# A change to a kernel

A Trainium2 kernel in Tile for eight cores. Each change is traced through the code before it is run; then its result is given, and at the end why.

## The inputs

From the reference program:

~~~python
D_MODEL = 2048
BATCH = 1
SEQ = 512
DEPTH = 1
CHUNK = 64
N_META = 16
SSM_WIDTH = D_MODEL // 2
SSM_GROUP = 16
SSM_GROUPS = SSM_WIDTH // SSM_GROUP
SSM_STATE = 64
SB_WIDTH = D_MODEL // 2
SB_HEADS = 8
SB_HEAD_DIM = SB_WIDTH // SB_HEADS
Q_BLOCK = 128
IN_WIDTH = 2 * SSM_WIDTH + 4 * SB_WIDTH
DEEPNORM_ALPHA = (2.0 * DEPTH) ** 0.25
DEEPNORM_BETA = (8.0 * DEPTH) ** -0.25
LN_EPS = 1e-5
DT_MIN = 1e-3
DT_MAX = 1e-1
kernel_name = "hybrid_s5_stickbreaking_gated_deepnorm"
~~~

The reference program's inputs, by name, type and shape, before any split over the cores:

~~~text
x: bfloat16 [1, 512, 2048]
meta_tokens: bfloat16 [16, 2048]
w_in: bfloat16 [1, 2048, 6144]
ssm_lambda_re: bfloat16 [1, 64, 64]
ssm_lambda_im: bfloat16 [1, 64, 64]
ssm_log_dt: bfloat16 [1, 64]
ssm_b_re: bfloat16 [1, 64, 64, 16]
ssm_b_im: bfloat16 [1, 64, 64, 16]
ssm_c_re: bfloat16 [1, 64, 16, 64]
ssm_c_im: bfloat16 [1, 64, 16, 64]
ssm_d: bfloat16 [1, 64, 16]
w_glu: bfloat16 [1, 1024, 2048]
b_glu: bfloat16 [1, 2048]
w_branch_ssm: bfloat16 [1, 1024, 2048]
w_branch_sb: bfloat16 [1, 1024, 2048]
w_gate: bfloat16 [1, 2048, 4096]
b_gate: bfloat16 [1, 4096]
w_out: bfloat16 [1, 2048, 2048]
ln_gain: bfloat16 [1, 2048]
ln_bias: bfloat16 [1, 2048]
~~~

## The kernel

This version passes the check below. Parts that the changes do not touch are left out, as marked.

~~~python
import math
import concourse.bass as bass
from concourse import mybir
from concourse.replica_groups import CoreAddress, get_dma_mask_from_physical, logical_to_physical_core_id
BF = mybir.dt.bfloat16
F32 = mybir.dt.float32
AF = mybir.ActivationFunctionType
OP = mybir.AluOpType
ALL = ("core_a", "core_b", "hbm")
ALPHA = 2.0 ** 0.25
EPS = 1e-5
TWO_PI = 2.0 * math.pi
C1 = 6.28125
C2 = TWO_PI - C1
MAGIC = 12582912.0
PI_SAFE = 3.1415925
NCH = 65
def input_shard_spec():
    return {
        "x": (None, None, ALL),
        "meta_tokens": (None, ALL),
        "ssm_lambda_re": (None, ALL, None),
        "ssm_lambda_im": (None, ALL, None),
        "ssm_log_dt": (None, ALL),
        "ssm_b_re": (None, ALL, None, None),
        "ssm_b_im": (None, ALL, None, None),
        "ssm_c_re": (None, ALL, None, None),
        "ssm_c_im": (None, ALL, None, None),
# ... lines 29 to 35 left out
def route_to_rank0(arm):
    rank = arm.logical % 8
    phys = [logical_to_physical_core_id(arm.logical - rank + r, arm.node_id_4) for r in range(8)]
    masks = [get_dma_mask_from_physical(p, phys[0]) for p in phys]
    dst = CoreAddress.from_physical(phys[0])
    return rank, dst.pnc, dst.rid, masks
def kernel(tc, ins, outs):
    nc = tc.nc
    x = ins["x"]
    out = outs[0]
    w_in = ins["w_in"]
    V, S, G, PE, SP = nc.vector, nc.scalar, nc.gpsimd, nc.tensor, nc.sync
    groups = [list(range(8))]
    with (
        tc.sbuf_pool(name="wt", bufs=1) as wt,
        tc.sbuf_pool(name="ac", bufs=1) as ac,
        tc.sbuf_pool(name="tm", bufs=2) as tm,
        tc.psum_pool(name="mm", bufs=4) as mm,
        tc.psum_pool(name="aux", bufs=3) as aux,
        tc.psum_pool(name="px", bufs=1) as px,
    ):
        z_all = ac.tile([128, 8, 512], BF, name="z_all")
        s_all = ac.tile([128, 8, 512], BF, name="s_all")
        o_all = ac.tile([128, 8, 512], BF, name="o_all")
        xT = ac.tile([128, 8, 2, 528], BF, name="xT")
# ... lines 61 to 64 left out
        if True:
            sem_of = {id(t): s for t, s in zip(shared, cc.sems)}
            def allgather(dst, src):
                s = sem_of[id(dst)]
                inc = cc.remote_dma_broadcast_einops(dst[:], src, remote_sem=s, repeat="R p f -> S p R f")
                cc.wait_inc(s, inc, acquire=[dst[:]])
            xc = ac.tile([128, 4, 256], BF, name="xc")
            xv = x[0].rearrange("(t p) d -> p t d", p=128)
            S.dma_start(out=xc[:, 0:2, :], in_=xv[:, 0:2, :])
            SP.dma_start(out=xc[:, 2:4, :], in_=xv[:, 2:4, :])
            pid = nc.partition_id()
            ms = tc.manual_schedule(engines={mybir.EngineType.DVE, mybir.EngineType.Pool, mybir.EngineType.PE, mybir.EngineType.Activation, mybir.EngineType.SP})
            ms.__enter__()
            pp_guard = tc.sbuf_pool(name="pp", bufs=1)
            pp = pp_guard.__enter__()
            zero = ac.tile([128, 528], BF, name="zero")
            V.memset(zero[:], 0.0)
            ident = ac.tile([128, 128], BF, name="ident")
# ... lines 83 to 87 left out
            swp = ac.tile([128, 128], BF, name="swp")
            V.tensor_copy(swp[:, 0:64], ident[:, 64:128])
            V.tensor_copy(swp[:, 64:128], ident[:, 0:64])
            sgn = ac.tile([128, 1], F32, name="sgn")
            V.memset(sgn[0:64], 1.0)
            V.memset(sgn[64:128], -1.0)
            blk = pp.tile([128, 8, 16], BF, name="blk")
            G.memset(blk[:], 1.0)
            G.affine_select(
                out=blk[:], in_=blk[:], compare_op=OP.is_ge, fill=0.0, base=0, pattern=[[-16, 8], [0, 16]],
                channel_multiplier=1,
            )
            G.affine_select(
                out=blk[:], in_=blk[:], compare_op=OP.is_ge, fill=0.0, base=15, pattern=[[16, 8], [0, 16]],
                channel_multiplier=-1,
            )
            emask = [ac.tile([128, 1], F32, name=f"emask{e}") for e in range(2)]
            for e in range(2):
                V.tensor_reduce(
                    out=emask[e][:], in_=blk[:].rearrange("p (q e) c -> p q e c", e=2)[:, :, e, 0:1],
                    axis=mybir.AxisListType.XY, op=OP.max,
                )
            nio = ac.tile([128, NCH], F32, name="nio")
            G.iota(nio[:], pattern=[[1, NCH]], base=0, channel_multiplier=0, allow_small_or_imprecise_dtypes=True)
            mt_sb = ac.tile([16, 256], BF, name="mt_sb")
            w6 = [(pp if i in (0, 2, 3) else wt).tile([128, 16, 128], BF, name=f"w6_{i}") for i in range(6)]
            def load_w6(i, c):
                return SP.dma_start(
                    out=w6[i][:].rearrange("p (r c) n -> p r c n", c=2)[:, :, c, :],
                    in_=w_in[0, :, bass.ds(pid * 128 + i * 1024, 128)].rearrange(
                        "(r c p) n -> p r c n", p=128, c=2
                    )[:, :, c, :],
                )
            nat = pp.tile([16, 128], BF, name="nat")
            natb = pp.tile([7, 128], BF, name="natb")
            ldt = ac.tile([128, 8], BF, name="ldt")
            bs1 = pp.tile([128, 8, 16], BF, name="bs1")
            cn1 = pp.tile([128, 128], BF, name="cn1")
            cn2 = pp.tile([128, 128], BF, name="cn2")
            cr = ins["ssm_c_re"][0].rearrange("g c p -> (g c) p")
            ci = ins["ssm_c_im"][0].rearrange("g c p -> (g c) p")
            wg = wt.tile([128, 16, 2, 256], BF, name="wg")
            def load_wg(i, c):
                SP.dma_start(
                    out=wg[:].rearrange("p (r c) i n -> p r c i n", c=2)[:, :, c, i, :],
                    in_=ins["w_gate"][0, :, bass.ds(pid * 256 + i * 2048, 256)].rearrange(
                        "(r c p) n -> p r c n", p=128, c=2
                    )[:, :, c, :],
                )
            S.dma_start(out=nat[0:8, 0:64], in_=ins["ssm_lambda_re"][0])
            S.dma_start(out=nat[8:16, 0:64], in_=ins["ssm_lambda_im"][0])
            S.dma_start(out=ldt[:], in_=ins["ssm_log_dt"][0].partition_broadcast(128))
            S.dma_start(out=mt_sb[:], in_=ins["meta_tokens"][:, :])
            load_wg(0, 0)
            SP.dma_start(out=cn1[:, 0:64], in_=cr)
            SP.dma_start(out=cn1[:, 64:128], in_=ci)
            wl = wt.tile([128, 8, 2, 128], BF, name="wl")
            wbb = wt.tile([128, 8, 256], BF, name="wbb")
            wbs = wt.tile([128, 8, 256], BF, name="wbs")
            wo = wt.tile([128, 16, 256], BF, name="wo")
            gain = ac.tile([128, 256], BF, name="gain")
            beta = ac.tile([128, 256], BF, name="beta")
            def load_rest():
                for i in (2, 3, 4, 5, 1):
                    load_w6(i, 0)
                    load_w6(i, 1)
                for i in range(2):
                    SP.dma_start(
                        out=wl[:, :, i, :],
                        in_=ins["w_glu"][0, :, bass.ds(pid * 128 + i * 1024, 128)].rearrange("(k p) c -> p k c", p=128),
                    )
                load_wg(1, 0)
                load_wg(1, 1)
                SP.dma_start(out=wbb[:], in_=ins["w_branch_sb"][0].rearrange("(k p) c -> p k c", p=128))
                SP.dma_start(out=wbs[:], in_=ins["w_branch_ssm"][0].rearrange("(k p) c -> p k c", p=128))
                SP.dma_start(out=wo[:], in_=ins["w_out"][0].rearrange("(k p) c -> p k c", p=128))
                SP.dma_start(out=gain[:], in_=ins["ln_gain"][0].partition_broadcast(128))
                SP.dma_start(out=beta[:], in_=ins["ln_bias"][0].partition_broadcast(128))
            mine = ac.tile([128, 2, 528], BF, name="mine")
            warm = aux.tile([128, 512], F32, name="aux", tag="aux")
            def warm_up(n):
                for _ in range(n):
                    PE.matmul(warm[:], lhsT=zero[:, 0:128], rhs=zero[:, 0:512], start=True, stop=True)
            pu = [mm.tile([128, 512], F32, name="mm", tag="mm") for _ in range(2)]
            WT = [ac.tile([128, 8, 128], BF, name=f"WT{e}") for e in range(2)]
            CP = ac.tile([128, 8, 8, 32], BF, name="CP")
            MT = ac.tile([128, 8, 128], BF, name="MT")
            COS = ac.tile([128, 8, NCH], F32, name="COS")
            SSIN = ac.tile([128, 8, NCH], F32, name="SSIN")
            RD = ac.tile([128, 8, NCH], F32, name="RD")
            W = pp.tile([128, 8, 128], BF, name="W")
            X1b = pp.tile([128, 128], BF, name="X1b")
            CW = pp.tile([128, 8, 128], BF, name="CW")
            par = ac.tile([128, 16], F32, name="par")
            bia = ac.tile([128, 7], F32, name="bia")
            hbias = ac.tile([128, 5], F32, name="hbias")
            def small(name, n=8):
                return ac.tile([128, n], F32, name=name)
            ra = pp.tile([128, 8, NCH], F32, name="ra")
            ka = pp.tile([128, 8, NCH], F32, name="ka")
            hpi = ac.tile([128, 1], F32, name="hpi")
            V.memset(hpi[:], math.pi / 2)
            def prep():
                pt = aux.tile([128, 24], BF, name="aux", tag="aux")
                PE.transpose(pt[:, 0:16], nat[:], ident[0:16, 0:16])
                V.tensor_copy(par[:], pt[:, 0:16])
                LR, LI = par[:, 0:8], par[:, 8:16]
                DT = small("DT")
                S.activation(DT[:], ldt[:], AF.Exp)
                yield
                xl = small("xl")
                th = small("th")
# ... lines 200 to 218 left out
                V.scalar_tensor_tensor(kt[:], rth[:], -1.0, rth[:], OP.mult, OP.max)
                yield
                sn = small("sn")
                cs = small("cs")
                S.activation(cs[:], kt[:], AF.Sin, scale=-1.0, bias=hpi[:])
                S.activation(sn[:], rth[:], AF.Sin)
                p8 = small("p8")
                k8 = small("k8")
                PR = ac.tile([128, 9, 8], F32, name="PR")
                PI = ac.tile([128, 9, 8], F32, name="PI")
# ... lines 229 to 231 left out
                V.tensor_scalar(k8[:], k8[:], -MAGIC, None, OP.add)
                V.scalar_tensor_tensor(p8[:], rth[:], 8.0 / TWO_PI, k8[:], OP.mult, OP.subtract)
                G.tensor_tensor(
                    ra[:], p8[:].unsqueeze(2).to_broadcast([128, 8, NCH]),
# ... lines 236 to 238 left out
                G.tensor_scalar(ka[:], ka[:], -MAGIC, None, OP.add)
                G.tensor_tensor(ra[:], ra[:], ka[:], OP.subtract)
                S.activation(SSIN[0:64], ra[0:64], AF.Sin, scale=2.0 * PI_SAFE)
                S.activation(SSIN[64:128], ra[64:128], AF.Sin, scale=-2.0 * PI_SAFE)
                S.activation(ka[:], ra[:], AF.Abs)
                S.activation(COS[:], ka[:], AF.Sin, scale=-TWO_PI, bias=hpi[:])
                yield
                V.tensor_tensor(PR[:, 1, :], mag[:], cs[:], OP.mult)
                V.tensor_tensor(PI[:, 1, :], mag[:], sn[:], OP.mult)
# ... lines 248 to 250 left out
                w4 = ac.tile([128, 4, 8], F32, name="w4")
                ft = [
# ... lines 253 to 257 left out
                    lambda: V.tensor_tensor(fr[:], w4[:, 2, :], w4[:, 0, :], OP.add),
                    lambda: V.tensor_tensor(fi[:], w4[:, 1, :], w4[:, 3, :], OP.subtract),
                    lambda: V.tensor_tensor(fr[:], fr[:], den[:], OP.mult),
                    lambda: V.tensor_tensor(fi[:], fi[:], den[:], OP.mult),
                ]
                tq = [ac.tile([128, 4, 8], F32, name=f"tq{i}") for i in range(4)]
                for m in (1, 2, 4):
# ... lines 265 to 269 left out
                    for f_ in ft[:2]:
                        f_()
                    V.tensor_tensor(PR[:, m + 1 : 2 * m + 1, :], tq[0][:, 0:m, :], tq[1][:, 0:m, :], OP.subtract)
                    V.tensor_tensor(PI[:, m + 1 : 2 * m + 1, :], tq[2][:, 0:m, :], tq[3][:, 0:m, :], OP.add)
                    for f_ in ft[2:3]:
                        f_()
                    ft = ft[3:]
                yield
                V.tensor_copy(cn2[:, 0:64], cn1[:, 64:128])
                V.tensor_copy(cn2[:, 64:128], cn1[:, 0:64])
                pc = aux.tile([128, 2, 128], BF, name="aux", tag="aux")
                PE.transpose(pc[:, 0, :], cn1[:], ident[:])
                PE.transpose(pc[:, 1, :], cn2[:], ident[:])
                pbs = aux.tile([128, 8, 16], F32, name="aux", tag="aux")
                PE.matmul(pbs[:], lhsT=swp[:], rhs=bs1[:], start=True, stop=True)
                Y1 = pp.tile([128, 8, 16], F32, name="Y1")
                Y2 = pp.tile([128, 8, 16], F32, name="Y2")
                V.tensor_scalar(Y1[:].rearrange("p g c -> p (g c)"), pc[:, 0, :], sgn[:], None, OP.mult)
                V.tensor_scalar(Y2[:].rearrange("p g c -> p (g c)"), pc[:, 1, :], -1.0, None, OP.mult)
                ca = pp.tile([128, 8, 9, 16], F32, name="ca")
                cb = pp.tile([128, 8, 9, 16], F32, name="cb")
# ... lines 291 to 299 left out
                bs2 = pp.tile([128, 8, 16], F32, name="bs2")
                V.tensor_scalar(bs2[:], pbs[:], sgn[:], -1.0, OP.mult, OP.mult)
                X1 = ac.tile([128, 8, 16], F32, name="X1")
                X2 = pp.tile([128, 8, 16], F32, name="X2")
                xt = [pp.tile([128, 8, 16], F32, name=f"xt{i}") for i in range(2)]
                fr_b = fr[:].unsqueeze(2).to_broadcast([128, 8, 16])
                fi_b = fi[:].unsqueeze(2).to_broadcast([128, 8, 16])
                V.tensor_tensor(X1[:], bs1[:], fr_b, OP.mult)
                V.tensor_tensor(xt[0][:], bs2[:], fi_b, OP.mult)
                V.tensor_tensor(X2[:], bs2[:], fr_b, OP.mult)
                V.tensor_tensor(xt[1][:], bs1[:], fi_b, OP.mult)
                V.tensor_tensor(X1[:], X1[:], xt[0][:], OP.add)
                V.tensor_tensor(X2[:], X2[:], xt[1][:], OP.subtract)
                wa = pp.tile([128, 8, 8, 16], F32, name="wa")
                wb = pp.tile([128, 8, 8, 16], F32, name="wb")
# ... lines 315 to 324 left out
                V.tensor_copy(X1b[:], X1[:].rearrange("p g c -> p (g c)"))
                yield
                V.tensor_copy(RD[:], r8[:].unsqueeze(2).to_broadcast([128, 8, NCH]))
                V.memset(RD[:, :, 0:1], 0.0)
                V.tensor_tensor(
                    CW[:].rearrange("p g (k c) -> p g k c", c=16), ca[:, :, 0:8, :], cb[:, :, 0:8, :], OP.add
                )
                yield
                for e in range(2):
                    G.tensor_tensor(
# ... lines 335 to 339 left out
            def own_transposed(i):
                c, a, b = xpiece[i]
                pxt = aux.tile([128, 256], BF, name="aux", tag="aux")
                for t in range(2):
                    PE.transpose(
                        pxt[:, t * 128 : 128 + t * 128], xc[:, 2 * (i % 2) + t, c * 128 : (c + 1) * 128], ident[:]
                    )
                return mine[:, c, a:b], pxt[:]
            def send_own(k, dst, src):
                s = cc.sems[len(shared) + k]
                inc = cc.remote_dma_broadcast_einops(dst, src, remote_sem=s, repeat=SEND[len(src.shape)])
                cc.wait_inc(s, inc, acquire=[dst])
            SEND = {2: "R p f -> S p R f", 3: "R p c f -> S p R c f"}
            def send_piece(i):
                c, a, b = xpiece[i]
                send_own(i, xT[:, :, c, a:b], mine[:, c, a:b])
            def partial(p, wslice, c, h, r0=0, r1=8):
                t0, n = (0, 512) if h is None else (256 * h, 256)
                for r in range(r0, r1):
                    PE.matmul(
                        p[:, t0 : t0 + n], lhsT=wslice(2 * r + c), rhs=xT[:, r, c, 16 + t0 : 16 + t0 + n],
                        start=(c == 0 and not h and r == 0), stop=(c == 1 and h != 0 and r == 7),
                        skip_group_check=True,
                    )
            wide = ((0, 272), (272, 528))
            def partial_wide(ps, wslice, c):
                for r in range(8):
                    for p, (a, b) in zip(ps, wide):
                        PE.matmul(
                            p[:, 0 : b - a], lhsT=wslice(2 * r + c), rhs=xT[:, r, c, a:b],
                            start=c == 0 and r == 0, stop=c == 1 and r == 7,
                        )
            u_sb = ac.tile([128, 528], BF, name="u_sb")
            q_sb = ac.tile([128, 512], BF, name="q_sb")
            k_sb = ac.tile([128, 528], BF, name="k_sb")
            gt = [[ac.tile([128, 512], F32, name=f"gt0{h}") for h in range(2)], [None, None]]
            def wu(k):
                return w6[0][:, k, :]
            def wgate(i, h):
                return lambda k: wg[:, k, i, h * 128 : (h + 1) * 128]
            def hold(ins_, after):
                tc.add_manual_dep(
                    ins_.ins, after.ins.name,
                    mybir.DependencyInfo(mybir.DependencyClass.Sync, mybir.DependencyReason.DATA),
                    reason="loads stay behind the exchange",
                )
            warm_up(5)
            own0 = V.tensor_copy(*own_transposed(0))
            send_piece(0)
            V.tensor_copy(*own_transposed(1))
            send_piece(1)
            hold(load_w6(0, 0), own0)
            V.tensor_copy(nat[0:16, 64:128], nat[0:16, 0:64])
            S.activation(*own_transposed(2), AF.Copy)
            send_piece(2)
            load_wg(0, 1)
            SP.dma_start(out=bs1[0:64], in_=ins["ssm_b_re"][0].rearrange("g p c -> p g c"))
            SP.dma_start(out=bs1[64:128], in_=ins["ssm_b_im"][0].rearrange("g p c -> p g c"))
            SP.dma_start(
                out=natb[0:2, :],
                in_=ins["b_glu"].rearrange("o (i c) -> (o i) c", i=2)[:, bass.ds(pid * 128, 128)],
            )
            for i in range(2):
                SP.dma_start(
                    out=natb[2 + 2 * i : 4 + 2 * i, :],
                    in_=ins["b_gate"][0, bass.ds(pid * 256 + i * 2048, 256)].rearrange("(h p) -> h p", p=128),
                )
            SP.dma_start(out=natb[6:7, :], in_=ins["ssm_d"].rearrange("o g c -> o (g c)"))
            load_w6(0, 1)
            load_rest()
            steps = prep()
            next(steps)
            warm_up(3)
            next(steps)
            S.activation(*own_transposed(3), AF.Copy)
            pmt = aux.tile([128, 2, 16], BF, name="aux", tag="aux")
            for c in range(2):
                PE.transpose(pmt[:, c, :], mt_sb[:, c * 128 : (c + 1) * 128], ident[0:16, 0:16])
            S.activation(mine[:, :, 0:16], pmt[:], AF.Copy)
            send_piece(3)
            send_own(4, xT[:, :, :, 0:16], mine[:, :, 0:16])
            warm_up(4)
            G.memset(CP[:], 0.0)
            next(steps)
            next(steps)
            pg0 = [mm.tile([128, 512], F32, name="mm", tag="mm") for h in range(2)]
            for tk in range(2):
                for h in range(2):
                    partial(pg0[h], wgate(0, h), 0, tk)
            for tk in range(2):
                o = 16 * (1 - tk)
                for r in range(8):
                    PE.matmul(
                        pu[tk][:, o : o + 256], lhsT=wu(2 * r), rhs=xT[:, r, 0, 16 + 256 * tk : 272 + 256 * tk],
                        start=r == 0, stop=False, skip_group_check=True,
                    )
            for tk in range(2):
                for h in range(2):
                    partial(pg0[h], wgate(0, h), 1, tk)
                    if tk == 0 and h == 0:
                        next(steps)
            ptb = aux.tile([128, 24], BF, name="aux", tag="aux")
            PE.transpose(ptb[:, 0:7], natb[:], ident[0:7, 0:7])
            S.activation(bia[:], ptb[:, 0:7], AF.Copy)
            S.activation(hbias[:], ptb[:, 1:6], AF.Copy, scale=0.5)
            for tk in range(2):
                o = 16 * (1 - tk)
                for r in range(8):
                    PE.matmul(
                        pu[tk][:, o : o + 256], lhsT=wu(2 * r + 1), rhs=xT[:, r, 1, 16 + 256 * tk : 272 + 256 * tk],
                        start=False, stop=tk == 1 and r == 7, skip_group_check=True,
                    )
            for c in range(2):
                for r in range(8):
                    PE.matmul(
                        pu[0][:, 0:16], lhsT=wu(2 * r + c), rhs=xT[:, r, c, 0:16], start=False,
                        stop=c == 1 and r == 7, skip_group_check=True,
                    )
            for p, (a, b) in zip(pu, wide):
                S.activation(u_sb[:, a:b], p[:, 0 : b - a], AF.Copy)
            for hf in range(2):
                pw = aux.tile([128, 4, 128], BF, name="aux", tag="aux")
                for j in range(4):
                    PE.transpose(pw[:, j, :], W[:, 4 * hf + j, :], ident[:])
                V.tensor_scalar(WT[0][:, 4 * hf : 4 * hf + 4, :], pw[:], emask[0][:], None, OP.mult)
                S.activation(WT[1][:, 4 * hf : 4 * hf + 4, :], pw[:], AF.Copy, scale=emask[1][:])
            next(steps)
            next(steps, None)
            pq = mm.tile([128, 512], F32, name="mm", tag="mm")
            partial(pq, lambda k: w6[2][:, k, :], 0, None)
            uv = u_sb[:].rearrange("p (n j) -> p n j", j=8)
            Sb = ac.tile([128, 8, NCH], BF, name="Sb")
            g0 = ac.tile([128, 8, NCH], F32, name="g0")
            g1 = ac.tile([128, 8, NCH], F32, name="g1")
            St = [aux.tile([128, 2, NCH], F32, name="aux", tag="aux") for q in range(3)]
            St.append(mm.tile([128, 2, NCH], F32, name="mm", tag="mm"))
# ... lines 476 to 482 left out
            for q in range(4):
                S.activation(Sb[:, 2 * q : 2 * q + 2, :], St[q][:], AF.Copy)
                V.tensor_tensor(g0[:, 2 * q : 2 * q + 2, :], St[q][:], COS[:, 2 * q : 2 * q + 2, :], OP.mult)
            for h in range(2):
                S.activation(gt[0][h][:], pg0[h][:], AF.Tanh, scale=0.5, bias=hbias[:, 1 + h : 2 + h])
            partial(pq, lambda k: w6[2][:, k, :], 1, None, 0, 4)
            for hf in range(2):
                sw = aux.tile([128, 4, NCH], F32, name="aux", tag="aux")
# ... lines 491 to 493 left out
            partial(pq, lambda k: w6[2][:, k, :], 1, None, 4, 8)
            S.activation(q_sb[:], pq[:], AF.Copy)
            for hf in range(2):
                pr = aux.tile([128, 4, 128], F32, name="aux", tag="aux")
# ... lines 498 to 510 left out
            Pt = ac.tile([128, 8, 64], BF, name="Pt")
            Qt = ac.tile([128, 8, 64], BF, name="Qt")
            V.tensor_tensor(Qt[:], g1[:, :, 1:NCH], SSIN[:, :, 1:NCH], OP.mult)
            V.tensor_tensor(Pt[:], g1[:, :, 1:NCH], COS[:, :, 1:NCH], OP.mult)
            pk = [mm.tile([128, 512], F32, name="mm", tag="mm") for _ in range(2)]
            partial_wide(pk, lambda k: w6[3][:, k, :], 0)
            py = px.tile([128, 64, 8], F32, name="py", tag="py")
# ... lines 518 to 523 left out
            ph = aux.tile([128, 8, 64], F32, name="aux", tag="aux")
            PE.matmul(ph[:], lhsT=swp[:], rhs=Qt[:], start=True, stop=False)
            PE.matmul(ph[:], lhsT=ident[:], rhs=Pt[:], start=False, stop=True)
            Hb = ac.tile([128, 8, 64], BF, name="Hb")
            S.activation(Hb[:], ph[:], AF.Copy)
            for p, (a, b) in zip(pk, wide):
                S.activation(k_sb[:, a:b], p[:, 0 : b - a], AF.Copy)
            pv = [mm.tile([128, 512], F32, name="mm", tag="mm") for _ in range(2)]
            partial_wide(pv, lambda k: w6[4][:, k, :], 0)
# ... lines 533 to 539 left out
            z_sb = ac.tile([128, 512], BF, name="z_sb")
            S.activation(z_sb[:], py[:].rearrange("p n j -> p (n j)"), AF.Gelu_apprx_tanh)
            allgather(z_all, z_sb[:])
            pp_guard.__exit__(None, None, None)
            lp_guard = tc.sbuf_pool(name="lp", bufs=1, reuse_waits="tile")
            lp = lp_guard.__enter__()
            partial_wide(pv, lambda k: w6[4][:, k, :], 1)
            vT = lp.tile([128, 640], BF, name="vT")
# ... lines 548 to 551 left out
            pg = mm.tile([128, 512], F32, name="mm", tag="mm")
            att = lp.tile([128, 1344], F32, name="att")
            a0 = 0
            for i in range(4):
                K = 144 + 128 * i
                tt = att[:, a0 : a0 + K]
                a0 += K
                tts.append(tt)
                for c0 in range(0, K, 264):
                    c1 = min(K, c0 + 264) if K > 400 else K
                    if c0 and K <= 400:
                        break
# ... lines 564 to 566 left out
                    pz = aux.tile([128, 512], F32, name="aux", tag="aux")
# ... lines 568 to 577 left out
            for i in range(4):
                K = 144 + 128 * i
# ... lines 580 to 582 left out
                it = tm.tile([128, 529], F32, name="att_i")
# ... lines 584 to 588 left out
                at = lp.tile([128, nb * 128], BF, name=f"att_a{i}")
                ats.append(at)
                G.memset(at[:, K : nb * 128], 0.0)
                V.tensor_tensor(at[:, 0:K], it[:, 1 : K + 1], it[:, 0:K], OP.subtract)
            v_sb = lp.tile([128, 5, 128], BF, name="v_sb")
            pvt = aux.tile([128, 5, 128], BF, name="aux", tag="aux")
            for b in range(5):
                PE.transpose(pvt[:, b, :], vT[:, b * 128 : (b + 1) * 128], ident[:])
            S.activation(v_sb[:], pvt[:], AF.Copy)
            partial(pg, lambda k: w6[5][:, k, :], 0, None, 3, 4)
            partial(pg, lambda k: w6[5][:, k, :], 0, None, 7, 8)
            partial(pg, lambda k: w6[5][:, k, :], 1, None)
            tg2 = lp.tile([128, 512], F32, name="tg2", tag="tga")
            S.activation(tg2[:], pg[:], AF.Tanh, scale=0.5)
            sgb = lp.tile([128, 512], F32, name="sgb", tag="tgb")
            V.scalar_tensor_tensor(sgb[:], tg2[:], 1.0, pg[:], OP.add, OP.mult)
            po = px.tile([128, 64, 8], F32, name="po", tag="py")[:].rearrange("p n j -> p (n j)")
            aTs = []
            def transpose_weights(i):
                nb = i + 2
                pat = aux.tile([128, 5, 128], BF, name="aux", tag="aux")
                for b in range(nb):
                    PE.transpose(pat[:, b, :], ats[i][:, b * 128 : (b + 1) * 128], ident[:])
                aT = lp.tile([128, nb, 128], BF, name=f"att_aT{i}")
                S.activation(aT[:], pat[:, 0:nb, :], AF.Copy)
                aTs.append(aT)
            pg1 = mm.tile([128, 512], F32, name="mm", tag="mm")
            for i in range(3):
# ... lines 617 to 620 left out
            tg1 = lp.tile([128, 512], F32, name="tg1", tag="tga")
# ... lines 622 to 629 left out
            ob = lp.tile([128, 512], BF, name="ob")
            V.tensor_tensor(ob[:], po, sgb[:], OP.mult)
            allgather(o_all, ob[:])
            sgs = lp.tile([128, 512], F32, name="sgs")
            V.scalar_tensor_tensor(sgs[:], tg1[:], 1.0, pg1[:], OP.add, OP.mult)
            pb = mm.tile([128, 512], F32, name="mm", tag="mm")
            for r in range(8):
                PE.matmul(pb[:], lhsT=wl[:, r, 1, :], rhs=z_all[:, r, :], start=r == 0, stop=r == 7)
            tB = lp.tile([128, 512], F32, name="tB", tag="tga")
            S.activation(tB[:], pb[:], AF.Tanh, scale=0.5, bias=hbias[:, 0:1])
            V.scalar_tensor_tensor(tB[:], tB[:], 1.0, sgs[:], OP.add, OP.mult)
            pa = mm.tile([128, 512], F32, name="mm", tag="mm")
            for r in range(8):
                PE.matmul(pa[:], lhsT=wl[:, r, 0, :], rhs=z_all[:, r, :], start=r == 0, stop=r == 7)
            s_sb = lp.tile([128, 512], BF, name="s_sb")
            V.scalar_tensor_tensor(s_sb[:], pa[:], bia[:, 0:1], tB[:], OP.add, OP.mult)
            allgather(s_all, s_sb[:])
            for h in range(2):
                gt[1][h] = lp.tile([128, 512], F32, name=f"gt1{h}")
            def gate1(t, hs):
                c0, c1 = 128 * t, 128 * t + 128
                for h in hs:
                    p = mm.tile([128, 512], F32, name="mm", tag="mm")
                    for k in range(16):
                        PE.matmul(
                            p[:, 0 : c1 - c0], lhsT=wgate(1, h)(k), rhs=xT[:, k // 2, k % 2, 16 + c0 : 16 + c1],
                            start=k == 0, stop=k == 15,
                        )
                    S.activation(
                        gt[1][h][:, c0:c1], p[:, 0 : c1 - c0], AF.Tanh, scale=0.5, bias=hbias[:, 3 + h : 4 + h]
                    )
            m2 = [lp.tile([128, 512], F32, name=f"m2_{h}") for h in range(2)]
            def branch_sb(t, hs=(0, 1)):
                c0, c1 = 128 * t, 128 * t + 128
                for h in hs:
                    p = mm.tile([128, 512], F32, name="mm", tag="mm")
                    for r in range(8):
                        PE.matmul(
                            p[:, 0 : c1 - c0], lhsT=wbb[:, r, h * 128 : (h + 1) * 128], rhs=o_all[:, r, c0:c1],
                            start=r == 0, stop=r == 7,
                        )
                    V.scalar_tensor_tensor(
                        m2[h][:, c0:c1], gt[1][h][:, c0:c1], 1.0, p[:, 0 : c1 - c0], OP.add, OP.mult
                    )
            pieces = [(128 * t, 128 * t + 128) for t in range(4)]
            mx = [lp.tile([128, 2, c1 - c0], BF, name=f"mx{c0}") for c0, c1 in pieces]
            m_all = [lp.tile([128, 8, 2, c1 - c0], BF, name=f"m_all{c0}") for c0, c1 in pieces]
            st_all = [lp.tile([128, 8, 6 if i < 3 else 12], F32, name=f"st_all{i}") for i in range(4)]
            f_all = [lp.tile([128, 8, 256], BF, name=f"f_all{i}") for i in range(4)]
            shared2 = [*m_all, *st_all, *f_all]
            resid = [lp.tile([128, 128], BF, name=f"resid{i}") for i in range(2)]
            G.tensor_scalar(resid[0][:], ident[:], 8.0 * ALPHA, None, OP.mult)
            V.scalar_tensor_tensor(resid[1][:], ident[:], 8.0 * ALPHA, resid[0][:], OP.mult, OP.subtract)
            cc_guard.__exit__(None, None, None)
            with tc.collective(replica_groups=groups, shared_outs=[t[:] for t in shared2], sems=len(shared2) + 1) as cc:
                sem_of.update({id(t): s for t, s in zip(shared2, cc.sems)})
                marks = {}
                def send_mixed(k, i, hs):
                    s = cc.sems[len(shared2)] if k else sem_of[id(m_all[i])]
                    dst = m_all[i][:, :, hs, :].rearrange("p r h t -> p r (h t)")
                    inc = cc.remote_dma_broadcast_einops(
                        dst, mx[i][:, hs, :].rearrange("p h t -> p (h t)"), remote_sem=s, repeat="R p f -> S p R f"
                    )
                    cc.wait_inc(s, inc, acquire=[dst])
                def branch_ssm(i):
                    c0, c1 = pieces[i]
                    n = c1 - c0
                    for h in range(2):
                        p = mm.tile([128, 512], F32, name="mm", tag="mm")
                        for r in range(8):
                            PE.matmul(
                                p[:, 0:n], lhsT=wbs[:, r, h * 128 : (h + 1) * 128], rhs=s_all[:, r, c0:c1],
                                start=r == 0, stop=r == 7,
                            )
                        t_ = tm.tile([128, 256], F32, name="m1")
                        V.scalar_tensor_tensor(t_[:, 0:n], gt[0][h][:, c0:c1], 1.0, p[:, 0:n], OP.add, OP.mult)
                        marks["mx"] = V.tensor_tensor(mx[i][:, h, :], t_[:, 0:n], m2[h][:, c0:c1], OP.add)
                        if i == 3:
                            send_mixed(h, i, slice(h, h + 1))
                    if i < 3:
                        send_mixed(0, i, slice(0, 2))
                warm_rs = lp.tile([128, 1], F32, name="warm_rs")
                nhalf = lp.tile([128, 1], F32, name="nhalf")
                V.memset(nhalf[:], -0.5)
                epst = lp.tile([128, 1], F32, name="epst")
                V.memset(epst[:], EPS / (ALPHA * ALPHA))
                eps8 = lp.tile([128, 1], F32, name="eps8")
                V.memset(eps8[:], 64.0 * EPS)
                hh = att[:, 0:768].rearrange("p (t c) -> p t c", t=3)
                hs = [[(0, 256, hh[:, t, :])] for t in range(3)]
                fin = lp.tile([128, 4, 256], BF, name="fin")
                def finish(t):
                    mv = tm.tile([128, 2], F32, name="mv")
                    V.bn_aggr(mv[:], st_all[t][:].rearrange("p r s -> p (r s)"))
                    rs = tm.tile([128, 1], F32, name="rs")
                    if t > 1:
                        S.activation(rs[:], mv[:, 1:2], AF.Sqrt, bias=(eps8 if t == 3 else epst)[:])
                    else:
                        V.tensor_scalar(rs[:], mv[:, 1:2], EPS / (ALPHA * ALPHA), None, OP.add)
                        G.tensor_tensor(rs[:], rs[:], nhalf[:], OP.pow)
                    n_ = tm.tile([128, 256], F32, name="nrm")
                    for a, b, h_ in hs[t]:
                        V.scalar_tensor_tensor(n_[:, a:b], h_, mv[:, 0:1], gain[:, a:b], OP.subtract, OP.mult)
                    if t > 1:
                        V.reciprocal(rs[:], rs[:])
                    V.scalar_tensor_tensor(fin[:, t, :], n_[:], rs[:], beta[:], OP.mult, OP.add)
                def send(ts):
                    for arm in tc.SwitchCoreId([mybir.EngineType.Pool], n=128):
                        rank, pnc, rid, masks = route_to_rank0(arm)
                        for t in ts:
                            s = sem_of[id(f_all[t])]
                            cc.remote_dma(
                                f_all[t][:, rank, :], fin[:, t, :], remote_sem=s, pid=pnc, routing_id=rid,
                                dma_engine_mask=masks[rank],
                            )
                            if rank == 0:
                                cc.wait_inc(s, sum(m.bit_count() for m in masks), acquire=[f_all[t][:]])
                def store(ts, afters):
                    for arm in tc.SwitchCoreId([mybir.EngineType.SP], n=128):
                        if arm.logical % 8 == 0:
                            for t in ts:
                                st_ = SP.dma_start(
                                    out=out[0, t * 128 : (t + 1) * 128, :],
                                    in_=f_all[t][:].rearrange("p r c -> p (r c)"),
                                )
                                if t in afters:
                                    tc.add_manual_dep(
                                        st_.ins, afters[t].ins.name,
                                        mybir.DependencyInfo(mybir.DependencyClass.Sync, mybir.DependencyReason.DATA),
                                        reason="stores to DRAM stay behind the exchange",
                                    )
                def project(t):
                    i = next(j for j, (c0, c1) in enumerate(pieces) if c0 <= 128 * t < c1)
                    o0 = 128 * t - pieces[i][0]
                    p = mm.tile([128, 512], F32, name="mm", tag="mm")
                    for h in range(2):
                        for r in range(8):
                            PE.matmul(
                                p[:, 0:256], lhsT=m_all[i][:, r, h, o0 : o0 + 128],
                                rhs=wo[:, 2 * r + h, :], start=(r == 0 and h == 0), stop=(r == 7 and h == 1),
                            )
                    marks["hh"] = V.scalar_tensor_tensor(hh[:, t, :], p[:, 0:256], 0.125 / ALPHA, xc[:, t, :], OP.mult, OP.add)
                    bst = tm.tile([128, 6], F32, name="bst")
                    marks["bn"] = V.bn_stats(bst[:], hh[:, t, :])
                    allgather(st_all[t], bst[:])
                def project_last(t):
                    ps = [mm.tile([128, 512], F32, name="mm", tag="mm") for _ in range(2)]
                    bst = tm.tile([128, 2, 6], F32, name="bst2")
                    for q in range(2):
                        cs_ = slice(128 * q, 128 * q + 128)
                        for i in range(2):
                            PE.matmul(ps[q][:, 0:128], lhsT=resid[i][:], rhs=xc[:, t, cs_], start=i == 0, stop=False)
                    for q in range(2):
                        cs_ = slice(128 * q, 128 * q + 128)
                        for h in range(2):
                            for r in range(8):
                                PE.matmul(
                                    ps[q][:, 0:128], lhsT=m_all[t][:, r, h, :], rhs=wo[:, 2 * r + h, cs_],
                                    start=False, stop=r == 7 and h == 1,
                                )
                        marks["bn"] = V.bn_stats(bst[:, q, :], ps[q][:, 0:128])
                    hs.append([(128 * q, 128 * q + 128, ps[q][:, 0:128]) for q in range(2)])
                    allgather(st_all[t], bst[:].rearrange("p q s -> p (q s)"))
                both = (0, 1)
                gate1(0, both)
                branch_sb(0)
                gate1(1, (0,))
                branch_sb(1, (0,))
                branch_ssm(0)
                gate1(1, (1,))
                branch_sb(1, (1,))
                branch_ssm(1)
                gate1(2, (0,))
                project(0)
                finish(0)
                allgather(f_all[0], fin[:, 0, :])
                gate1(2, (1,))
                project(1)
                branch_sb(2)
                branch_ssm(2)
                finish(1)
                allgather(f_all[1], fin[:, 1, :])
                gate1(3, both)
                S.activation(warm_rs[:], epst[:], AF.Sqrt)
                branch_sb(3)
                branch_ssm(3)
                mx_mark = marks["mx"]
                project(2)
                store([0, 1], {1: mx_mark})
                project_last(3)
                finish(2)
                finish(3)
                send([2, 3])
                store([2, 3], {2: marks["bn"]})
                ms.__exit__(None, None, None)
            lp_guard.__exit__(None, None, None)
~~~

## The check

Each version is built for the chip and then run in the instruction-level simulator with its race detector on. The run must end, and the outputs must be finite and agree with the reference within bounds. A version can fail by a data race, a semaphore race, a deadlock, NaN or inf, wrong values, a read of memory that it has not written, or a refusal by the build. The simulator fills memory that was never written with NaN and refuses most reads of bytes that still belong to an earlier tile. Tile gives a tile its slot at its first write; tiles of one tag take their slots in the order in which the code first writes them, while other ready work may be reordered; a deadlock over slots is found when the kernel is built. The race detector takes semaphore waits and drains, with what follows from them, as order. Queue order serves between TensorE's matmuls and transposes, except in the row-tile case below; on another engine it does not order a compute instruction's write after an earlier compute instruction's read, whatever the distance. It also counts as data races, when nothing orders them, two engines on one PSUM bank and 32-partition quadrant, reads included; two matmuls from different row tiles of one tiling mode into one bank and quadrant; and two Pool instructions in which different Q7 cores both read or both write the same 16 partitions, the cores being counted from each operand's start partition. A wait on an engine's compute instruction covers its earlier compute instructions. Most reads of SBUF or PSUM bytes last written under another tensor's name are refused, padding included.

## Change 1, to the kernel above

~~~diff
--- before.py
+++ after.py
@@ -139,8 +139,8 @@
             S.dma_start(out=ldt[:], in_=ins["ssm_log_dt"][0].partition_broadcast(128))
             S.dma_start(out=mt_sb[:], in_=ins["meta_tokens"][:, :])
             load_wg(0, 0)
-            SP.dma_start(out=cn1[:, 0:64], in_=cr)
-            SP.dma_start(out=cn1[:, 64:128], in_=ci)
+            SP.dma_start(out=bs1[0:64], in_=ins["ssm_b_re"][0].rearrange("g p c -> p g c"))
+            SP.dma_start(out=bs1[64:128], in_=ins["ssm_b_im"][0].rearrange("g p c -> p g c"))
             wl = wt.tile([128, 8, 2, 128], BF, name="wl")
             wbb = wt.tile([128, 8, 256], BF, name="wbb")
             wbs = wt.tile([128, 8, 256], BF, name="wbs")
@@ -390,11 +390,9 @@
             send_piece(1)
             hold(load_w6(0, 0), own0)
             V.tensor_copy(nat[0:16, 64:128], nat[0:16, 0:64])
-            S.activation(*own_transposed(2), AF.Copy)
-            send_piece(2)
             load_wg(0, 1)
-            SP.dma_start(out=bs1[0:64], in_=ins["ssm_b_re"][0].rearrange("g p c -> p g c"))
-            SP.dma_start(out=bs1[64:128], in_=ins["ssm_b_im"][0].rearrange("g p c -> p g c"))
+            SP.dma_start(out=cn1[:, 0:64], in_=cr)
+            SP.dma_start(out=cn1[:, 64:128], in_=ci)
             SP.dma_start(
                 out=natb[0:2, :],
                 in_=ins["b_glu"].rearrange("o (i c) -> (o i) c", i=2)[:, bass.ds(pid * 128, 128)],
@@ -409,6 +407,8 @@
             load_rest()
             steps = prep()
             next(steps)
+            S.activation(*own_transposed(2), AF.Copy)
+            send_piece(2)
             warm_up(3)
             next(steps)
             S.activation(*own_transposed(3), AF.Copy)
@@ -716,8 +716,10 @@
                 eps8 = lp.tile([128, 1], F32, name="eps8")
                 V.memset(eps8[:], 64.0 * EPS)
                 hh = att[:, 0:768].rearrange("p (t c) -> p t c", t=3)
-                hs = [[(0, 256, hh[:, t, :])] for t in range(3)]
+                hgn = tm.tile([128, 256], F32, name="hgn", bufs=1)
                 fin = lp.tile([128, 4, 256], BF, name="fin")
+                ngain = lp.tile([128, 256], BF, name="ngain")
+                G.tensor_scalar(ngain[:], gain[:], -1.0, None, OP.mult)
                 def finish(t):
                     mv = tm.tile([128, 2], F32, name="mv")
                     V.bn_aggr(mv[:], st_all[t][:].rearrange("p r s -> p (r s)"))
@@ -728,11 +730,15 @@
                         V.tensor_scalar(rs[:], mv[:, 1:2], EPS / (ALPHA * ALPHA), None, OP.add)
                         G.tensor_tensor(rs[:], rs[:], nhalf[:], OP.pow)
                     n_ = tm.tile([128, 256], F32, name="nrm")
-                    for a, b, h_ in hs[t]:
-                        V.scalar_tensor_tensor(n_[:, a:b], h_, mv[:, 0:1], gain[:, a:b], OP.subtract, OP.mult)
+                    if t == 3:
+                        V.scalar_tensor_tensor(n_[:], ngain[:], mv[:, 0:1], hgn[:], OP.mult, OP.subtract)
+                    else:
+                        V.scalar_tensor_tensor(n_[:], hh[:, t, :], mv[:, 0:1], gain[:], OP.subtract, OP.mult)
+                    yield
                     if t > 1:
                         V.reciprocal(rs[:], rs[:])
                     V.scalar_tensor_tensor(fin[:, t, :], n_[:], rs[:], beta[:], OP.mult, OP.add)
+                    yield
                 def send(ts):
                     for arm in tc.SwitchCoreId([mybir.EngineType.Pool], n=128):
                         rank, pnc, rid, masks = route_to_rank0(arm)
@@ -781,6 +787,8 @@
                             PE.matmul(ps[q][:, 0:128], lhsT=resid[i][:], rhs=xc[:, t, cs_], start=i == 0, stop=False)
                     for q in range(2):
                         cs_ = slice(128 * q, 128 * q + 128)
+                        if q:
+                            next(f2)
                         for h in range(2):
                             for r in range(8):
                                 PE.matmul(
@@ -788,8 +796,11 @@
                                     start=False, stop=r == 7 and h == 1,
                                 )
                         marks["bn"] = V.bn_stats(bst[:, q, :], ps[q][:, 0:128])
-                    hs.append([(128 * q, 128 * q + 128, ps[q][:, 0:128]) for q in range(2)])
                     allgather(st_all[t], bst[:].rearrange("p q s -> p (q s)"))
+                    next(f2)
+                    for q in range(2):
+                        cs_ = slice(128 * q, 128 * q + 128)
+                        V.tensor_tensor(hgn[:, cs_], ps[q][:, 0:128], ngain[:, cs_], OP.mult)
                 both = (0, 1)
                 gate1(0, both)
                 branch_sb(0)
@@ -801,24 +812,23 @@
                 branch_ssm(1)
                 gate1(2, (0,))
                 project(0)
-                finish(0)
+                list(finish(0))
                 allgather(f_all[0], fin[:, 0, :])
                 gate1(2, (1,))
                 project(1)
                 branch_sb(2)
                 branch_ssm(2)
-                finish(1)
+                list(finish(1))
                 allgather(f_all[1], fin[:, 1, :])
                 gate1(3, both)
                 S.activation(warm_rs[:], epst[:], AF.Sqrt)
                 branch_sb(3)
                 branch_ssm(3)
-                mx_mark = marks["mx"]
                 project(2)
-                store([0, 1], {1: mx_mark})
+                store([0, 1], {1: marks["hh"]})
+                f2 = finish(2)
                 project_last(3)
-                finish(2)
-                finish(3)
+                list(finish(3))
                 send([2, 3])
                 store([2, 3], {2: marks["bn"]})
                 ms.__exit__(None, None, None)
~~~

### Trace

1. The diff, hunk by hunk.
 - Hunk 1: the early SP loads become `bs1[0:64]` and `bs1[64:128]` instead of `cn1` (pool `pp`, shapes unchanged).
 - Hunk 2: the `cn1` loads take the old place of the `bs1` loads. `own_transposed(2)` and `send_piece(2)` leave this place.
 - Hunk 3: those two come back after the first `next(steps)`. This touches tag `aux`, `mine` and `cc.sems[len(shared)+2]`.
 - Hunk 4: list `hs` goes. New are `hgn` (pool `tm`, [128,256] F32, `bufs=1`) and `ngain` (pool `lp`, [128,256] BF), filled on Pool.
 - Hunk 5: `finish` becomes a generator with two yields, and t=3 uses a new formula.
 - Hunks 6 and 7: `project_last` advances `f2` twice and writes `hgn` from PSUM.
 - Hunk 8: `list(finish(...))`, `f2 = finish(2)`, and the store mark for t=1 becomes `marks["hh"]`.

2. Load swap. Does a reader meet unwritten bytes? `bs1` is read by the `pbs` matmul and the X products, after both halves are loaded. `cn1` is read by `V.tensor_copy(cn2[:, 0:64], cn1[:, 64:128])`, in a `prep` section reached only by a later `next(steps)`. Both loads are written before that in program order, and Tile derives the waits. `load_w6(0, 0)` waits for `own0`, a Vector copy that needs no SP load of `cn1`. Closed.

3. `aux` slots, three of them. `warm` is written first by `warm_up(5)` and lives until `warm_up(4)`, so two slots rotate. The new order is pxt0 in B, pxt1 in C, `pt` in B, pxt2 in C, pxt3 in B, `pmt` in C.
 `pt` waits for `own0`. pxt2 waits for the Vector copy of piece 1. pxt3 waits for `V.tensor_copy(par[:], pt[:, 0:16])`. pmt waits for the ScalarE copy of pxt2. On ScalarE, `DT` Exp precedes that copy and needs only `ldt`. No cycle forms.

4. Piece 2. Is it sent on every core before a wait on it? `send_piece(2)` keeps its own semaphore index and is issued before `partial(pg0[h], wgate(0, h), 1, tk)`. The c=0 partials also come after all four pieces. `xpiece` is left out, but the indices passed to it do not change. Closed.

5. `ngain`. `G.tensor_scalar(ngain[:], gain[:], -1.0, None, OP.mult)` reads `gain`, loaded by `load_rest`, and both operands are in SBUF from partition 0, so each Q7 core keeps its own 16 partitions. Negating bf16 is exact. The operands are legal.

6. Algebra for t=3. `hgn = ps * ngain = -ps*gain`. Then `n_ = ngain*mean - hgn = gain*(ps - mean)`, the old `(h_ - mean)*gain`. `rs` still uses `eps8`, so the factor 8 cancels as before. For t<3, `hs[t]` held a single entry `(0, 256, hh[:, t, :])`, which the else branch repeats. Values agree.

7. PSUM in `project_last`. Is a bank shared by two engines at once? Trip q=0: PE writes `ps[0]`, Vector `bn_stats` reads `ps[0]`. Trip q=1: `next(f2)` runs `bn_aggr` of `st_all[2]`, Sqrt and the `nrm` write, all in SBUF; PE writes `ps[1]`, another bank. The `hgn` multiplies read each `ps[q]` after its last matmul. Each has one PSUM input, the other being `ngain` in SBUF. No later matmul takes tag `mm`. Closed.

8. Generator trips. First `next(f2)` stops after `n_`, the second after `fin[:, 2, :]`, so `send([2, 3])` finds both columns written. `mv`, `rs` and `nrm` have two slots: t=2 holds one, and t=3 takes the slot of t=1, finished by `list(finish(1))`. `hgn` is written in columns 0:128 and 128:256 before `list(finish(3))` reads it.

9. Can Vector now hang on `st_all[2]`? Its wait sits before the second `bn_stats`, but every core issues `allgather(st_all[2], ...)` in `project(2)`, which needs only `m_all[2]`, sent in `branch_ssm(2)`. No core's send waits on the later statistic. The `marks["hh"]` used by the store is the Vector write of `project(2)`, also earlier. Closed.

10. Space. The growth is 1024 bytes (`hgn`) plus 512 (`ngain`), 1536 per partition. Is there room? The kernel reuses `att` for `hh`, so the sum is formed, with small tiles rounded to 32 bytes.
 - `wt`: three `w6` 12288, `wg` 16384, `wl` 4096, `wbb` 4096, `wbs` 4096, `wo` 8192: 49152.
 - `ac`, large: `z_all`, `s_all`, `o_all` 24576; `xT` 16896; `xc` 2048; `zero` 1056; `mt_sb` 512; `gain`, `beta` 1024; `mine` 2112; `WT` 4096; `CP` 4096; `MT` 2048; `COS`, `SSIN`, `RD` 6240; `u_sb`, `q_sb`, `k_sb` 3136; `gt` 4096; `Sb` 1056; `g0`, `g1` 4160; `Pt`, `Qt`, `Hb` 3072; `z_sb` 1024: 81248.
 - `ac`, small: `ident`, `swp` 512; `X1` 512; `PR`, `PI` 576; `w4`, `tq` 640; `nio` 288; `par`, `bia`, `hbias` 128; `sgn`, `emask`, `hpi`, `ldt` 160; the seven printed `small` tiles 224: 3040.
 - `tm`, two slots each: `att_i` 4288, `m1` 2048, `nrm` 2048, `mv` 64, `rs` 64, `bst` 64, `bst2` 128: 8704.

11. `lp`, which takes the place of the smaller `pp`:
 - `vT` 1280, `att` 5376, `att_a0..3` 3584, `v_sb` 1280, `tga` and `tgb` 4096, `att_aT` 3584, `ob` 1024, `sgs` 2048, `s_sb` 1024: 23296.
 - `gt1` 4096, `m2` 4096, `mx` 2048, `m_all` 16384, `st_all` 960, `f_all` 16384, `resid` 512, `fin` 2048, four [128,1] tiles 128: 46656.
 Together 69952.
 Before the change: 49152 + 81248 + 3040 + 8704 + 69952 = 212096. The Trainium skill's SBUF page gives 224 KiB active less 16 KiB of descriptor scratch, about 208 KiB, which is 212992. The passing kernel then has 896 bytes left for unprinted allocations, a count consistent with its passing.

12. After the change: 212096 + 1536 = 213632, which is 640 above 212992 from printed tiles alone. Can anything give it back? No tile is removed; `hs` was a list of views. `hgn` has its own name, so it shares no slot with `m1` or `nrm`, and `bufs=1` is already counted. `ngain` has its own name in `lp` while `resid`, `f_all` and the rest are open. Dropping all rounding returns roughly 0.5 KiB, short of 640, while names such as `rth`, `kt`, `mag`, `fr`, `fi`, `den` and `r8`, used but allocated in omitted lines, add about 224 more. The page words the limit as approximate, so the exact builder figure is the one uncertainty.

13. Weighing. Ordering, slots, PSUM banks and algebra close. The riskiest data access, Vector reading `ps[q]` for `hgn`, is closed by the matmul waits and separate banks. What remains is space: the two new tiles take the printed total past the usable partition, met at build before any run. The forecast is a refusal for lack of SBUF, with doubt only over the exact limit.

Verdict before the run: the build refuses it (chance of passing: 40 in 100).

### Result

The version was refused by the build.

~~~text
ValueError: Not enough space for pool "lp" with 68.8125 kb per partition, max_allocated=0 in MemoryType.SB. There was 67.75 kb per partition left
Pool allocated at kernel.py:589
~~~

## Trying a fix

Step 12 found it: `lp` needs 68.8125 kb, 69952 + 512 bytes with `ngain`, and finds 67.75 kb, 1024 having gone to `hgn`: 1088 short. Dropping either tile alone is not enough; both fit in `att`, idle above column 768.

~~~diff
--- before.py
+++ after.py
@@ -717,8 +717,8 @@
                 V.memset(eps8[:], 64.0 * EPS)
                 hh = att[:, 0:768].rearrange("p (t c) -> p t c", t=3)
-                hgn = tm.tile([128, 256], F32, name="hgn", bufs=1)
+                hgn = att[:, 768:1024]
                 fin = lp.tile([128, 4, 256], BF, name="fin")
-                ngain = lp.tile([128, 256], BF, name="ngain")
-                G.tensor_scalar(ngain[:], gain[:], -1.0, None, OP.mult)
+                ngain = att[:, 1024:1280]
+                G.tensor_scalar(ngain, gain[:], -1.0, None, OP.mult)
                 def finish(t):
                     mv = tm.tile([128, 2], F32, name="mv")
@@ -732,5 +732,5 @@
                     n_ = tm.tile([128, 256], F32, name="nrm")
                     if t == 3:
-                        V.scalar_tensor_tensor(n_[:], ngain[:], mv[:, 0:1], hgn[:], OP.mult, OP.subtract)
+                        V.scalar_tensor_tensor(n_[:], ngain, mv[:, 0:1], hgn, OP.mult, OP.subtract)
                     else:
                         V.scalar_tensor_tensor(n_[:], hh[:, t, :], mv[:, 0:1], gain[:], OP.subtract, OP.mult)
~~~

`tm` and `lp` return to their old sizes, leaving 448 bytes. Columns 768 to 1279 are disjoint from `hh`, and their attention use ends before these writes, with Tile supplying the waits on `att`. `ngain` becomes F32, which keeps the negated values exact. The remaining risk is a fault that the refusal hid, in the moved piece 2 or the split `finish`; the trace closes both, so a pass is likely. Chance of passing: 86 in 100.

The patched version passed the check.

The run confirms that the freed 1536 bytes suffice, and that the piece 2 move, the load swap and the split `finish` pass together in the patched version; none was tested alone, and the patched version was not run on a chip. The patch cures the fault for the check. It gives up only the bf16 form of `ngain` and the two separate tiles; both values now live in `att`. That the attention use of those columns of `att` ends before the new writes was judged partly over left-out lines; the passing run raised no fault there.

## Why change 1 failed

The deciding rule is the allocator's fit test in the message: a pool must fit in what the pools already open leave of a partition. The Trainium skill's SBUF page gives the budget of about 208 KiB that the sum agrees with.

Before the change, 448 bytes of margin protected these lines. `hs` held only views, `hh` was already a view of `att`, and t=3 read its values from PSUM, so none of them took new space. The two new tiles asked for 1536.

On a chip. The build refuses this version, so no program exists and nothing reaches a chip.

The trace in hindsight. Steps 10 to 12 decided it. The sum of step 11 plus the 512 bytes of `ngain` agrees with the message to the byte.

Step 12's 640 bytes over 212992 counts printed tiles only. With the same rounding and limit, the message implies 448 bytes of unprinted allocations, so the passing kernel's margin was 448 of the 896 that step 11 left open.

The result does not settle the exact limit: 212992 is consistent with the message, but only with those 448 unprinted bytes, a figure itself derived from that limit. Steps 3 and 4 rested partly on left-out lines of `prep` and `xpiece`. The build stopped first, so the failing version's ordering was not run; the patched version keeps the load swap, the later `send_piece(2)` and the split `finish`, and raised no fault there.

To carry over. When a change adds tiles to a kernel whose pools nearly fill a partition, add every open pool in bytes, taking for each tag its largest tile padded to 32 bytes times its number of slots, and count a growth in an outer pool such as `tm` against what remains for a pool opened later such as `lp`.
